# A change to a kernel

A Trainium2 kernel in raw Bass. Each change is traced through the code before it is run; then its result is given, and at the end why.

## The inputs

From the reference program:

~~~python
D_MODEL = 1024
BATCH = 1
SEQ = 256
DEPTH = 2
HEAD_DIM = 64
HEADS_A = 8
HEADS_B = 8
HEADS_C = 8
WIDTH = HEADS_A * HEAD_DIM
N_BRANCH = 3
ROPE_DIM = HEAD_DIM // 4
ROPE_THETA = 500000.0
MOBA_BLOCK = 256
MOBA_TOPK = 3
MOBA_Q_CHUNK = 32
IDX_HEADS = 8
IDX_DIM = 64
DSA_TOPK_MAX = 256
Q_BLOCK = 128
RMS_EPS = 1e-6
SECTION_SIZES = (
    WIDTH, WIDTH, WIDTH, WIDTH,
    WIDTH, WIDTH, WIDTH, WIDTH,
    WIDTH, WIDTH, WIDTH, WIDTH,
    IDX_HEADS * IDX_DIM, IDX_DIM, IDX_HEADS,
    HEADS_C,
    N_BRANCH * D_MODEL,
)
D_IN = sum(SECTION_SIZES)
SPLIT_POINTS = tuple(int(v) for v in np.cumsum(SECTION_SIZES)[:-1])
GRID_W = 64
CTX_LEN = 256
N_FOURIER_GROUPS = 4
FOURIER_GROUP_DIM = D_MODEL // 8
FOURIER_WIDTH = N_FOURIER_GROUPS * FOURIER_GROUP_DIM
N_SGU_HEADS = 4
SGU_HEAD_DIM = D_MODEL // 8
SGU_WIDTH = N_SGU_HEADS * SGU_HEAD_DIM
CHUNK = 128
EVEN_IN_WIDTH = FOURIER_WIDTH + 2 * SGU_WIDTH
EVEN_OUT_WIDTH = FOURIER_WIDTH + SGU_WIDTH
NA_HEADS = 16
def setup_inputs(seed=0):
    out = dict(first_inputs(seed))
    for name, value in second_inputs(seed + 1).items():
        if name != "x":
            out[name + "_2"] = value
    return out
def setup_inputs(seed=0):
    import zlib
    import numpy as np
    out = dict(_drawn_inputs(seed))
    spreads = {}
    factors = {'norm_gain': 3.842,
     'even_b_s_2': 3.418,
     'odd_q_g_2': 8.0,
     'odd_k_g_2': 8.0,
     'odd_rpb_2': 38.052,
     'ffn_conv_b_2': 8.0}
    for name, (base, spread) in spreads.items():
        noise = np.random.default_rng([zlib.crc32(name.encode()), seed]).standard_normal(out[name].shape)
        drawn = base * np.exp(spread * noise) if base else spread * noise
        out[name] = __import__('jax').numpy.asarray(drawn.astype(out[name].dtype))
    for name, factor in factors.items():
        out[name] = (out[name] * factor).astype(out[name].dtype)
    return out
~~~

## The kernel

This version passes the check below. Parts that the changes do not touch are left out, as marked.

~~~python
from contextlib import ExitStack
import numpy as np
import concourse.bass as bass
from concourse import mybir
F32 = mybir.dt.float32
F32R = mybir.dt.float32r
ALU = mybir.AluOpType
ACT = mybir.ActivationFunctionType
AX = mybir.AxisListType
P = 128
D = 1024
KC = D // P
SEQ = 256
CTX = 256
DEPTH = 2
# ... lines 16 to 28 left out
TOPK = 64
DMA_SCRATCH = 16 * 1024
SBUF_BYTES = 224 * 1024
SLOTS = 4
UNIT = 2048
# ... lines 34 to 47 stand in the diff
_n = 0
for _name, _count in (("norm_gain", 16), ("final_gain", 8), ("norm1", 16), ("norm2", 16), ("conv_w", 132),
                      ("conv_b", 44), ("c", 8), ("c_ctx", 8), ("q_g", 1), ("k_g", 1), ("pad", 6), ("ada_b", 96)):
    ROWS[_name] = _n
    _n += _count
VROWS = 384
assert _n <= VROWS
def constants():
    t = {}
    i = np.arange(P)
    t["ident"] = np.eye(P, dtype=np.float32)
    inv = np.power(np.float32(500000.0), -np.arange(0, 16, 2, dtype=np.float32) / np.float32(16))
    ang = np.arange(SEQ, dtype=np.float32)[:, None] * inv[None, :].astype(np.float32)
# ... lines 61 to 106 left out
        self.layer = 0
    def step(self, *names):
        self.count[self.part] += 1
        for name in names:
            self.names[(self.part, name)] = self.count[self.part]
        return 1
# ... lines 113 to 130 left out
    def at(self, name, before=False):
        if before and self.part == "layer":
            return self.layer * self.total("layer") + (self.total("start") + self.known.get(("layer", name), 0))
        for part in (self.part, "layer", "start"):
            if (part, name) in self.known and not (before and part == "end"):
                return self.value(part, self.known[(part, name)])
        assert not self.known, name
        return 1
# ... lines 139 to 154 left out
BATCHES = [(x, qt, hg) for x in "iabc" for qt in range(2) for hg in range(2)]
TURNS = {2 * k + 6: k for k in range(4, len(BATCHES))}
TURN_AT = {k: (6, 11) if k in (7, 15) else (3, 9) for k in TURNS.values()}
def layer_order():
    order, ada = [], [0]
# ... lines 160 to 163 left out
    for n, (kind, i) in enumerate(layer_units()):
# ... lines 165 to 174 left out
        if n >= 4 and n % 2 == 0:
            if k < len(BATCHES):
                order.append(("scores", k))
            if 4 <= k - 1 < len(BATCHES):
                order.append(("values", k - 1))
# ... lines 180 to 185 stand in the diff
            order += [("small turn",), ("h", 0), ("log f",), ("rope", "ki")]
        if n == 3:
            order.append(("csum",))
        if n in (3, 5):
            order.append(("rope", {3: "qa", 5: "ka"}[n]))
# ... lines 191 to 218 left out
UNITS = [(kind, i) for what, *rest in ORDER if what == "unit" for kind, i in [rest]]
# ... lines 220 to 234 left out
    order = [("final root",), ("second root",)]
# ... lines 236 to 240 left out
        order.extend((what, NORM[kind], c, s) for c in chunks for what in ("squares", "sums"))
# ... lines 242 to 385 left out
def program(nc, ins, out, known):
    with ExitStack() as ctx:
        at = [DMA_SCRATCH]
        def sb(name, shape, dt=F32, offset=None):
            size = 4 * int(np.prod(shape[1:]))
            if offset is None:
                offset = at[0]
                at[0] += (size + 31) // 32 * 32
            return nc.alloc_sbuf_tensor_at(name, shape, dt, offset=offset)
        def bank(name, shape):
            return ctx.enter_context(nc.psum_tensor(name, shape, F32))
        def sem(name):
            return ctx.enter_context(nc.semaphore(name))
# ... lines 399 to 401 left out
        ada_raw = sb("ada_raw", [P, UNIT])
        ident = sb("ident", [P, P])
        ones = sb("ones", [P, P])
        vec = sb("vec", [P, VROWS])
        mod = sb("mod", [P, DEPTH, 48, 2])
# ... lines 407 to 422 left out
        qk = [sb(f"qk{s}", [P, 8, SEQ]) for s in range(2)]
# ... lines 424 to 430 left out
        scaled = sb("scaled", [P, 4, SEQ])
        probs_at = at[0]
        probs = [sb(f"probs{s}", [P, 4, SEQ]) for s in range(2)]
        probs_t = sb("probs_t", [P, 2, 4, P])
        gates = [t[:, :, :].rearrange("p (a b) t -> p a b t", a=2)[:, i, :, :] for t in (scaled, probs[0]) for i in range(2)]
        rope = sb("rope", [P, 2, SEQ])
        causal = sb("causal", [P, 2, SEQ])
        upto = sb("upto", [P, 2, SEQ])
        picked = sb("picked", [P, 2, SEQ])
        isc = sb("isc", [P, SEQ])
        csum_t = sb("csum_t", [P, SEQ], F32R)
        logf = sb("logf", [P, 2, P])
        small_at = at[0]
        w_small = sb("w_small", [P, KC, 80])
        w_small_lo = sb("w_small_lo", [P, KC, 80], F32R, offset=small_at)
# ... lines 446 to 454 left out
        add_parts = sb("add_parts", [P, 2 * PACK])
        s_cols = sb("s_cols", [P, KC, S_AT + 32])
        token_rstd1 = sb("token_rstd1", [P, 2])
        fbias = sb("fbias", [P, DEPTH, 8])
# ... lines 459 to 461 left out
        f_min = sb("f_min", [P, 2, 8])
        f_log = sb("f_log", [P, 2, 8])
        csum_q = sb("csum_q", [P, 2, 8])
        negmax = sb("negmax", [P, 2, 4])
# ... lines 466 to 475 stand in the diff
        c_t_at = at[0]
        c_t = sb("c_t", [P, KC, CTX])
        root_at = at[0]
        m_root = sb("m_root", [P, 512])
# ... lines 480 to 484 left out
        assert h2_hi_at % 512 == 448
# ... lines 486 to 528 left out
        out_sb = sb("out_sb", [P, 2, D], offset=h2_at)
        c_in = sb("c_in", [P, 2, D], offset=f_hi_at)
        c_n = sb("c_n", [P, 2, D], offset=f_hi_at + 8192)
        last_sq = sb("last_sq", [P, 8, SEQ], offset=f_lo_at)
        y_sq = sb("y_sq", [P, 2, 2, SEQ], offset=f_lo_at + 8192)
        used2 = max(used2, area + 16384)
        late_raw = (ada_raw, sb("late_raw", [P, UNIT], offset=h2_at))
        s_row = sb("s_row", [P, 2, D], offset=h2_at + 8192)
# ... lines 537 to 542 stand in the diff
        banks_g = bank("banks_g", [P, BANKS, 512])
        bank_g = [banks_g[:, i, :] for i in range(BANKS)]
        bank_s = bank("bank_s", [P, 4, SEQ])
        bank_t = bank("bank_t", [P, 4, P])
        bank_o = bank("bank_o", [P, 512])
        bank_m = bank("bank_m", [P, 512])
# ... lines 549 to 554 stand in the diff
        x_loaded = [sem(f"x_loaded{n}") for n in range(2)]
        half_loaded, half_lo = sem("half_loaded"), sem("half_lo")
        consts_loaded, rope_loaded = sem("consts_loaded"), sem("rope_loaded")
        small_loaded = sem("small_loaded")
        stored = sem("stored")
        ctx_loaded = [sem(f"ctx_loaded{t}") for t in range(2)]
        end_loaded = sem("end_loaded")
        ctx_ready, ctx_turned, ctx_h, ctx_split = (sem(n) for n in ("ctx_ready", "ctx_turned", "ctx_h", "ctx_split"))
        ctx_high = sem("ctx_high")
        odd_loaded = sem("odd_loaded")
        bias_loaded = [sem(f"bias_loaded{n}") for n in range(3)]
        dve_start = sem("dve_start")
        x_gained, x_squared, first_lo = sem("x_gained"), sem("x_squared"), sem("first_lo")
        sp_passed, dve_passed, pe_passed = sem("sp_passed"), sem("dve_passed"), sem("pe_passed")
        pe_, act_, dve_, pool_ = (Steps(known.get(n)) for n in ("pe", "act", "dve", "pool"))
        every = (pe_, act_, dve_, pool_)
        def enter(part, layer=0):
# ... lines 572 to 590 left out
        FINISH = ((0, 4), (4, 7), (7, KC))
        def finish_bank(n, t):
            flat = [bank_s[:, 2 * t_:2 * t_ + 2, :].rearrange("p a b -> p (a b)") for t_ in range(2)]
            flat += [bank_o[:, :], bank_t[:, :, :].rearrange("p a b -> p (a b)")]
            c0, c1 = FINISH[n]
# ... lines 596 to 620 left out
        def _(sp):
# ... lines 622 to 624 left out
            sp.dma_start(vec_in, ins["vectors"].rearrange("(a p) f -> p a f", p=P)).then_inc(vec_loaded, 16)
# ... lines 626 to 629 left out
            for layer in range(DEPTH):
# ... lines 631 to 634 left out
                for u, (kind, i) in enumerate(UNITS):
                    before = (u - SLOTS) % len(UNITS)
                    if layer or u >= SLOTS:
                        sp.wait_ge(pe_steps, pe_.at(f"unit{before}", before=u < SLOTS))
                        sp.sem_inc(sp_passed, 1)
# ... lines 640 to 645 left out
                    else:
                        dst = slot.rearrange("p (c n) -> p c n", c=KC)
                        if kind == "out":
                            src = ins["w_out"][layer:layer + 1].rearrange("l (c p) n -> (l p) c n", p=P)[
# ... lines 650 to 653 left out
                            src = columns(Q_IDX0 + i * 256, 256)
                        else:
                            section = "abc".index(kind[1]) * 4 + "qkvg".index(kind[0])
                            src = columns(section * WIDTH + i * 256, 256)
                    if (layer, u) == (0, 0):
# ... lines 659 to 664 stand in the diff
                            sp.wait_ge(pe_steps, pe_.at("values15"))
                        sp.dma_start(c_in[:, t, :], ins["ctx"][0, t * P:t * P + P, :]).then_inc(ctx_loaded[t], 16)
                    if u == (1 if layer else 2):
                        if layer:
                            sp.wait_ge(pe_steps, pe_.at("small", before=True))
                        sp.dma_start(w_small[:, :, :], columns(K_IDX0, 80)).then_inc(small_loaded, 16)
                    if (layer, u) == (0, 2):
                        for dst, src in ((rope[:, :, :], ins["rope"]), (pick[:, :], ins["pick"]),
                                         (fbias[:, :, :].rearrange("p l h -> p (l h)"),
                                          ins["forget_bias"].rearrange("(o l) h -> o (l h)", o=1
                                                                       ).to_broadcast([P, DEPTH * 8]))):
                            sp.dma_start(dst, src).then_inc(rope_loaded, 16)
                    if (layer, u) == (0, 3):
                        for dst, src in ((upto[:, :, :], ins["upto"]), (causal[:, :, :], ins["causal"]),
                                         (add_parts[:, :], ins["add_parts"])):
# ... lines 680 to 687 stand in the diff
            enter("end")
            for u, (kind, i) in enumerate(END_UNITS):
                if u >= SLOTS:
                    sp.wait_ge(pe_steps, pe_.at(f"unit{u - SLOTS}"))
                else:
                    sp.wait_ge(pe_steps, pe_.at(f"unit{len(UNITS) + u - SLOTS}", before=True))
                if u in LATE_LOAD:
# ... lines 695 to 701 stand in the diff
                                     ).then_inc(s_loaded, 16)
                    elif n > 1:
                        sp.wait_ge(dve_steps, dve_.at(f"late ada{LATE[n - 2]}"))
                    sp.dma_start(late_raw[n % 2][:, :].rearrange("p (m k) -> p m k", m=2),
                                 ins["ada_t"][256 * t:256 * t + 256, :].rearrange("(m p) k -> p m k", p=P)
# ... lines 707 to 709 left out
                if kind in ("up0", "up1"):
                    src = ins["w_up"][int(kind[2])].rearrange("(c p) (g n) -> p c g n", p=P, g=2)
                    for gv in range(2):
                        sp.dma_start(slot.rearrange("p (c g n) -> p c g n", c=KC, g=2)[:, :, gv, :],
# ... lines 714 to 720 left out
                else:
                    dst = slot.rearrange("p (c n) -> p c n", c=KC)
                    name, c0 = {"f": ("even_in", 0), "u": ("even_in", 512), "vs": ("even_in", 1024),
# ... lines 724 to 726 left out
                sp.dma_start(dst, src).then_inc(raw_loaded[u % SLOTS], 16)
                if u == 2:
                    sp.dma_start(w_s[:, :, :], ins["w_s"].rearrange("g p q -> p g q")).then_inc(end_loaded, 16)
# ... lines 730 to 732 left out
                    sp.dma_start(dft_c[:, :], ins["dft_c"]).then_inc(end_loaded, 16)
                    sp.dma_start(dft_t[:, :, :, :], ins["dft_t"]).then_inc(end_loaded, 16)
            for n, (c0, c1) in enumerate(FINISH):
                cols = slice(c0 * P, c1 * P)
                sp.wait_ge(act_steps, act_.at(f"out{n}"))
                sp.dma_start(out.rearrange("o (t p) f -> p (o t) f", p=P)[:, :, cols], out_sb[:, :, cols]
                             ).then_inc(stored, 16)
            sp.wait_ge(stored, 16 * len(FINISH))
        @block.tensor
        def _(pe):
            enter("start")
            pe.sem_inc(pe_steps, pe_.total("layer") or 1)
# ... lines 745 to 752 left out
            last.then_inc(pe_steps, pe_.step("vec turned"))
# ... lines 754 to 763 left out
            def sum_squares(layer):
                if layer == 0:
                    pe.wait_ge(act_steps, act_.at("vec"))
# ... lines 767 to 769 left out
                pe.wait_ge(dve_steps, dve_.at("gated15", before=True))
# ... lines 771 to 777 left out
            def turn(k, kt):
                pe.wait_ge(dve_steps, dve_.at(f"probs{k}"))
                if (k, kt) == (4, 0):
                    pe.wait_ge(act_steps, act_.at(f"turned15 {BATCHES[15][1]}", before=True))
# ... lines 782 to 790 left out
            for layer in range(DEPTH):
# ... lines 792 to 795 left out
                for what, *arg in ORDER:
                    if what == "unit":
# ... lines 798 to 812 left out
                        for j in range(2 if kind == "branch" else 1):
# ... lines 814 to 819 left out
                            else:
                                pe.wait_ge(act_steps, act_.at(f"empty{b3}", before=k < BANKS))
# ... lines 822 to 860 left out
                    elif what == "ada":
# ... lines 862 to 864 left out
                        pe.wait_ge(ada_loaded, layer * (16 * PACK) + 16 * (i + 1))
                        pe.sem_inc(pe_passed, 1)
                        k = JOBS[("ada", i, 0)]
                        b3 = (k - BANKS) % len(JOBS)
                        if evacuator(JOB_AT[b3][0]) == "dve":
                            pe.wait_ge(dve_steps, dve_.at(f"empty{b3}", before=k < BANKS))
                        else:
                            pe.wait_ge(act_steps, act_.at(f"empty{b3}", before=k < BANKS))
# ... lines 873 to 879 left out
                        last.then_inc(pe_steps, pe_.step(f"ada{i}"))
                    elif what == "ctx turn" and layer == DEPTH - 1:
                        b, = arg
                        if b == 0:
                            pe.wait_ge(ctx_ready, 8)
                            pe.wait_ge(dve_steps, dve_.at("masked15"))
                            pe.wait_ge(act_steps, act_.at(f"turned15 {BATCHES[15][1]}"))
                            pe.wait_ge(dve_steps, dve_.at("mod now"))
# ... lines 888 to 892 left out
                    elif what == "ada turn":
                        i, = arg
                        pe.wait_ge(pool_steps, pool_.at(f"ada sum{PACK * (i + 1) - 1}"))
                        if i == 0:
                            pe.wait_ge(consts_loaded, 16 * CONSTS)
                            pe.wait_ge(dve_steps, dve_.at("mod now", before=True))
# ... lines 899 to 905 left out
                        last.then_inc(pe_steps, pe_.step(f"ada turn{i}"))
# ... lines 907 to 1091 left out
            def finish(n):
                c0, c1 = FINISH[n]
# ... lines 1094 to 1403 left out
        def _(act):
            enter("start")
            act.sem_inc(act_steps, act_.total("layer") or 1)
            act.dma_start(ident[:, :], ins["ident"]).then_inc(vec_loaded, 16)
# ... lines 1408 to 1412 left out
            act.wait_ge(pe_steps, pe_.at("vec turned"))
            nc.scalar.activation(vec[:, :].rearrange("p (a b) -> p a b", a=3), bank_t[:, 0:3, :], ACT.Copy
                                 ).then_inc(act_steps, act_.step("vec"))
# ... lines 1416 to 1442 left out
            for layer in range(DEPTH):
                enter("layer", layer)
                act_.again()
                def high(u):
# ... lines 1447 to 1450 left out
                    act.wait_ge(pe_steps, pe_.at(f"unit{(u - SLOTS) % len(UNITS)}", before=AHEAD <= u < SLOTS))
# ... lines 1452 to 1458 left out
                for what, *arg in ORDER:
                    if what == "unit":
# ... lines 1461 to 1464 left out
                            high(u + AHEAD)
                        if u in TURNS and BATCHES[TURNS[u]][1]:
                            turned_out(TURNS[u], 1)
                        for j in range(2 if kind == "branch" else 1):
# ... lines 1469 to 1474 stand in the diff
                                    act.wait_ge(pe_steps, pe_.at("scores3" if kind == "qb" else "scores7"))
                                c = (0 if kind[0] == "q" else 4) + 2 * i
                                dst = qk[SETS[kind[1]]][:, c:c + 2, :]
                            elif kind[0] == "v":
# ... lines 1479 to 1505 left out
                    elif what == "ada":
                        i, = arg
                        act.wait_ge(pe_steps, pe_.at(f"ada{i}"))
                        dst = ada_row[:, :]
                        if i == 0:
                            act.wait_ge(pe_steps, pe_.at("ada turn0", before=True))
                            dst = ada_sum[:, :]
                        elif i != 1:
                            act.wait_ge(pool_steps, pool_.at(f"ada sum{i - 1}"))
# ... lines 1515 to 1520 stand in the diff
                        if layer < DEPTH - 1:
                            squares(i)
                        else:
                            nc.scalar.activation(last_sq[:, 2 * i:2 * i + 2, :], x_t[:, 2 * i:2 * i + 2, :], ACT.Square
# ... lines 1525 to 1527 left out
                    elif what == "x gain":
                        i, = arg
                        act.wait_ge(dve_steps, dve_.at(f"empty{JOBS[('out', i, 0)]}"))
                        if layer == DEPTH - 1 and i >= 2:
# ... lines 1532 to 1546 left out
                    elif what == "ctx prep" and layer == DEPTH - 1:
                        i, = arg
                        if i == 0:
                            act.wait_ge(dve_steps, dve_.at("gated15"))
                            for t in range(2):
                                act.wait_ge(ctx_loaded[t], 16)
                                nc.scalar.activation(c_n[:, t, :], c_in[:, t, :], ACT.Square,
                                                     accum_out=token_root[:, 2 + t:3 + t]).then_inc(ctx_ready, 1)
# ... lines 1555 to 1563 left out
                    elif what == "sumsq":
# ... lines 1565 to 1568 left out
                        nc.scalar.activation(token_root1[:, :], bank_o[:, SUM_COL:SUM_COL + 2] if layer else
                                             token_root1[:, :], ACT.Sqrt,
                                             scale=1.0 / D, bias=eps[:, 0:1]).then_inc(act_steps, act_.step("root"))
                        act.wait_ge(small_loaded, layer * 16 + 16)
                        act.wait_ge(pe_steps, pe_.at("small", before=True))
                        act.wait_ge(pool_steps, pool_.at(f"ada sum{PACK - 1}", before=True))
                        nc.scalar.activation(w_small_hi[:, :, :], w_small[:, :, :], ACT.Copy
                                             ).then_inc(act_steps, act_.step("small hi"))
# ... lines 1577 to 1580 left out
                    elif what == "h":
# ... lines 1582 to 1584 left out
                        if half == 0:
                            act.wait_ge(pe_steps, pe_.at(f"unit{len(UNITS) - 1}", before=True))
                        nc.scalar.activation(h_hi[:, c, :], h[:, c, :], ACT.Copy
                                             ).then_inc(act_steps, act_.step(f"h hi{half}"))
                    elif what == "small":
                        act.wait_ge(pe_steps, pe_.at("small"))
                        act.wait_ge(dve_steps, dve_.at("picked", before=True))
                        nc.scalar.activation(small_rows, bank_m[0:80, 0:SEQ], ACT.Copy
                                             ).then_inc(act_steps, act_.step("small rows"))
                    elif what == "small turn":
                        act.wait_ge(pe_steps, pe_.at("small turn"))
# ... lines 1596 to 1609 left out
                    elif what == "scores":
# ... lines 1611 to 1620 left out
                        else:
                            act.wait_ge(dve_steps, dve_.at(f"negmax{k}"))
                            for s in range(4):
                                last = nc.scalar.activation(pb[:, s, 0:nk], pb[:, s, 0:nk], ACT.Exp,
                                                            bias=negmax[:, k % 2, s:s + 1],
                                                            accum_out=rowsum[:, k % 2, s:s + 1])
# ... lines 1627 to 1643 left out
            def high(u):
                n = size(END_UNITS[u][0])
                act.wait_ge(raw_loaded[u % SLOTS], end_value[u])
                act.wait_ge(pe_steps, pe_.at(f"unit{len(UNITS) - SLOTS + u if u < SLOTS else u - SLOTS}",
                                             before=u < SLOTS))
# ... lines 1649 to 1676 left out
            for what, *arg in END:
# ... lines 1678 to 1694 left out
                elif what == "x norm":
                    c, = arg
                    act.wait_ge(dve_steps, dve_.at(f"x norm{c}"))
                    nc.scalar.activation(h2_hi[:, c, 0:SEQ], h2[:, c, 0:SEQ], ACT.Identity,
                                         bias=mod[:, 0, mod_col(0) + c, 0:1]).then_inc(act_steps, act_.step(f"x hi2 {c}"))
# ... lines 1700 to 1903 left out
                elif what == "finish":
                    n, = arg
                    c0, c1 = FINISH[n]
# ... lines 1907 to 1917 left out
        def _(pool):
            enter("start")
            pool.sem_inc(pool_steps, pool_.total("layer") or 1)
# ... lines 1921 to 1925 left out
            for layer in range(DEPTH):
                enter("layer", layer)
                pool_.again()
                before = "rope r"
                for what, *arg in ORDER:
# ... lines 1931 to 1951 left out
                    before = "rope " + x
# ... lines 1953 to 1970 left out
        def _(dve):
            enter("start")
            dve.sem_inc(dve_steps, dve_.total("layer") or 1)
# ... lines 1974 to 2013 left out
            for layer in range(DEPTH):
# ... lines 2015 to 2038 left out
                for what, *arg in ORDER:
                    if what == "unit":
# ... lines 2041 to 2046 left out
                        for j in range(2 if kind == "branch" else 1):
# ... lines 2048 to 2065 left out
                            elif kind == "out":
                                own()
                                nc.vector.tensor_tensor(x_t[:, 2 * i:2 * i + 2, :], gb, x_t[:, 2 * i:2 * i + 2, :],
                                                        ALU.add).then_inc(dve_steps, dve_.step(f"empty{k}"))
                            else:
                                gg = g[SETS[kind[1]]][:, 2 * i:2 * i + 2, :]
                                dve.wait_ge(act_steps, act_.at(f"tanh{k}"))
                                nc.vector.scalar_tensor_tensor(gg, gg, 1.0, gb, ALU.add, ALU.mult).then_inc(
# ... lines 2074 to 2098 left out
                    elif what == "ctx prep" and layer == DEPTH - 1 and arg[0] == 1:
# ... lines 2100 to 2102 left out
                        nc.vector.scalar_tensor_tensor(
                            m_gain[:, :, :], mod[:, 0, mod_col(1):mod_col(1) + KC, :], 1.0,
                            vec[:, n:n + KC].rearrange("p (c o) -> p c o", o=1).to_broadcast([P, KC, 2]),
                            ALU.add, ALU.mult).then_inc(ctx_ready, 1)
# ... lines 2107 to 2113 left out
                    elif what == "sumsq":
# ... lines 2115 to 2117 left out
                        dve.wait_ge(act_steps, act_.at("small hi"))
                        nc.vector.tensor_tensor(w_small_lo[:, :, :], w_small[:, :, :], w_small_hi[:, :, :].bitcast(F32),
                                                ALU.subtract).then_inc(dve_steps, dve_.step("small lo"))
# ... lines 2121 to 2144 left out
                    elif what == "small turn":
                        dve.wait_ge(pe_steps, pe_.at("small turn"))
# ... lines 2147 to 2150 left out
                        for t in range(2):
# ... lines 2152 to 2154 left out
                            nc.vector.scalar_tensor_tensor(w_f[:, t, 8:16], wf[:, t, 8:16], token_rstd1[:, t:t + 1],
                                                           fbias_now[:, :], ALU.mult, ALU.add).then_inc(
# ... lines 2157 to 2194 left out
                    elif what == "scores":
# ... lines 2196 to 2199 left out
                        if x == "i":
                            dve.wait_ge(act_steps, act_.at(f"relu{k}"))
                            for s in range(4):
# ... lines 2203 to 2207 left out
                                else:
                                    nc.vector.scalar_tensor_tensor(isc[:, 0:nk], pb[:, s, 0:nk], w_f[:, qt, hh:hh + 1],
                                                                   isc[:, 0:nk], ALU.mult, ALU.add).then_inc(
                                        dve_steps, dve_.step(f"index{k}"))
                            if hg == 1:
                                own()
                                nc.vector.scalar_tensor_tensor(work[:, 0:nk], causal[:, qt, 0:nk], FILL / NEG,
                                                               isc[:, 0:nk], ALU.mult, ALU.add).then_inc(
                                    dve_steps, dve_.step("ranked"))
                        else:
# ... lines 2218 to 2220 left out
                            nc.vector.scalar_tensor_tensor(pb[:, :, 0:nk], bank_s[:, :, 0:nk], SCALE, mask,
                                                           ALU.mult, ALU.add).then_inc(dve_steps,
# ... lines 2223 to 2243 left out
                    elif what == "topk":
# ... lines 2245 to 2254 left out
                        if r == 3:
# ... lines 2256 to 2259 left out
                            nc.vector.scalar_tensor_tensor(picked[:, qt, 0:nk], work[:, 0:nk], -NEG,
                                                           causal[:, qt, 0:nk], ALU.mult, ALU.add).then_inc(
# ... lines 2262 to 2272 left out
                    elif what == "o low":
                        k, = arg
                        x, qt, hg = BATCHES[k]
                        t = slice(qt * P, qt * P + P)
                        dve.wait_ge(act_steps, act_.at(f"o hi{k}"))
                        c = 4 * "abc".index(x) + 2 * hg
# ... lines 2279 to 2284 stand in the diff
                        of = slice(2 * PACK * layer, 2 * PACK * (layer + 1))
                        bias_ = vec[:, ROWS["ada_b"] + 2 * PACK * layer:ROWS["ada_b"] + 2 * PACK * (layer + 1)]
                        nc.vector.tensor_tensor(
                            mod[:, :, :, :].rearrange("p l c s -> p (l c) s")[:, of, :].rearrange(
                                "p (u m) s -> p m u s", m=2),
                            bank_m[:, ADA_COL:ADA_COL + 4 * PACK].rearrange("p (m u s) -> p m u s", m=2, s=2),
                            bias_.rearrange("p (u m o) -> p m u o", m=2, o=1).to_broadcast([P, 2, PACK, 2]),
                            ALU.add).then_inc(dve_steps, dve_.step("mod now"))
# ... lines 2293 to 2302 left out
            def gain_all(tag):
# ... lines 2304 to 2307 left out
                nc.vector.scalar_tensor_tensor(
                    m_gain[:, :, 0:ns], mod[:, ly, mod_col(3 * w + 1):mod_col(3 * w + 1) + KC, 0:ns], 1.0,
                    vec[:, col:col + KC].rearrange("p (c o) -> p c o", o=1).to_broadcast([P, KC, ns]),
                    ALU.add, ALU.mult).then_inc(dve_steps, dve_.step("m gain"))
# ... lines 2312 to 2349 left out
            for what, *arg in END:
                if what in ("ahead", "ahead lo"):
                    low(END_U[tuple(arg)])
                elif what == "late ada":
# ... lines 2354 to 2356 left out
                    if n == 0:
                        dve.wait_ge(act_steps, act_.at("s row"))
                    w = late_raw[n % 2][:, :].rearrange("p (m k) -> p m k", m=2)
                    for s_ in range(2 if t < 8 else 1):
                        for m in range(2):
                            own()
                            nc.vector.scalar_tensor_tensor(late_all[:, :], w[:, m, :], 1.0, s_row[:, s_, :], ALU.mult,
                                                           ALU.mult, accum_out=late_sum[:, s_, 2 * t + m:2 * t + m + 1]
                                                           ).then_inc(dve_steps, dve_.step(f"late ada{t}"))
                elif what == "late mod":
# ... lines 2367 to 2370 left out
                    nc.vector.tensor_tensor(mod[:, 1, of, 0], late_sum[:, 0, of], vec[:, b0 + 24 * n:b0 + 24 * n + 24],
                                            ALU.add).then_inc(dve_steps, dve_.step(f"late mod{n}"))
# ... lines 2373 to 2377 left out
                elif what == "part" and arg[0] != "vs":
# ... lines 2379 to 2382 left out
                    for m in range(2 if kind == "eo" else 1):
# ... lines 2384 to 2386 left out
                        nc.vector.scalar_tensor_tensor(xs, end_bank(k)[:, m * SEQ:m * SEQ + SEQ], gate, xs,
                                                       ALU.mult, ALU.add).then_inc(dve_steps, dve_.step(f"empty{k}"))
# ... lines 2389 to 2410 left out
                elif what == "x split":
                    c, = arg
                    dve.wait_ge(act_steps, act_.at(f"x hi2 {c}"))
                    nc.vector.scalar_tensor_tensor(h2_lo[:, c, 0:SEQ], h2[:, c, 0:SEQ],
                                                   mod[:, 0, mod_col(0) + c, 0:1], h2_hi[:, c, 0:SEQ].bitcast(F32),
                                                   ALU.add, ALU.subtract).then_inc(dve_steps, dve_.step(f"x split{c}"))
# ... lines 2417 to 2422 left out
                elif what == "unit":
# ... lines 2424 to 2435 left out
                    if up:
# ... lines 2437 to 2440 left out
                        for tap, to, of in ((0, slice(1, SEQ), slice(0, SEQ - 1)), (2, slice(0, SEQ - 1), slice(1, SEQ))):
                            own()
                            nc.vector.scalar_tensor_tensor(cv[:, :, to], gb[:, :, of], conv_col(ly, tap, i),
                                                           cv[:, :, to], ALU.mult, ALU.add).then_inc(
# ... lines 2445 to 2449 left out
                    for j in range(end_jobs(kind, i)):
# ... lines 2451 to 2465 left out
                        for m, s_, src in todo:
                            xs = x_streams[s_][:, m, :]
                            nc.vector.scalar_tensor_tensor(xs, src, mod[:, ly, part + m, s_:s_ + 1], xs,
                                                           ALU.mult, ALU.add).then_inc(dve_steps,
# ... lines 2470 to 2474 left out
                elif what == "sums":
# ... lines 2476 to 2479 left out
                    if c:
                        own()
                        t = slice(s_ * SEQ, s_ * SEQ + SEQ)
                        nc.vector.tensor_tensor(h2[:, 0, t], h2[:, 0, t], h2[:, c, t], ALU.add).then_inc(
# ... lines 2484 to 2490 left out
                elif what == "chunk":
# ... lines 2492 to 2502 left out
                    else:
                        nc.vector.scalar_tensor_tensor(h2_lo[:, c, t], h2[:, c, t], shift, h2_hi[:, c, t].bitcast(F32),
                                                       ALU.add, ALU.subtract).then_inc(
# ... lines 2506 to 2516 left out
                elif what == "v norm":
# ... lines 2518 to 2521 left out
                    nc.vector.tensor_reduce(v_sum[:, :], v_sq[:, :, :].rearrange("p t (g c) -> p (t g) c", g=4), AX.X,
                                            ALU.add).then_inc(dve_steps, dve_.step("v sum"))
# ... lines 2524 to 2561 left out
                elif what == "qk spread":
                    x, half = arg
                    nt = SEQ if x == "q" else 512
                    for c in range(4 * half, 4 * half + 4):
# ... lines 2566 to 2569 left out
                        nc.vector.scalar_tensor_tensor(dst, dst, vec[:, n:n + 1], src, ALU.mult, ALU.mult).then_inc(
                            dve_steps, dve_.step(f"normed{x}{c}"))
                elif what == "near scores":
# ... lines 2573 to 2578 left out
                    nc.vector.tensor_tensor(sbk[:, :, 0:SEQ], sbk[:, :, 0:SEQ], backwards(bt), ALU.add).then_inc(
# ... lines 2580 to 2601 left out
def vectors(inputs):
    parts = [inputs["norm_gain"], inputs["final_gain"], inputs["norm1_g_2"], inputs["norm2_g_2"],
             inputs["ffn_conv_w_2"], inputs["ffn_conv_b_2"], inputs["c_2"], inputs["c_ctx_2"],
             inputs["odd_q_g_2"], inputs["odd_q_g_2"], inputs["odd_k_g_2"], inputs["odd_k_g_2"],
             np.zeros(6 * P, np.float32), inputs["ada_b_2"]]
    flat = np.concatenate([np.asarray(a).reshape(-1) for a in parts])
    return np.concatenate([flat, np.zeros(VROWS * P - flat.size, np.float32)]).reshape(VROWS, P)
def kernel(**inputs):
    import concourse.bacc as bacc
    from concourse.bass_utils import run_bass_kernel_spmd as run
    arrays = {name: np.ascontiguousarray(inputs[key]) for name, key in (
        ("x", "x"), ("w_in", "w_in"), ("w_branch", "w_branch"), ("w_out", "w_out"), ("forget_bias", "forget_bias"),
        ("ada_w", "ada_w_2"), ("ctx", "ctx_2"), ("w_up", "ffn_w_up_2"), ("w_down", "ffn_w_down_2"))}
    for name, key in (("even_in", "even_w_in_2"), ("even_out", "even_w_out_2"), ("w_s", "even_w_s_2"),
                      ("b_s", "even_b_s_2"), ("qkv", "odd_w_qkv_2"), ("odd_out", "odd_w_o_2")):
        arrays[name] = np.ascontiguousarray(inputs[key][0])
# ... lines 2618 to 2623 stand in the diff
    def build(known):
        nc = bacc.Bacc("TRN2", target_bir_lowering=False, num_devices=1)
        ins = {n: nc.dram_tensor(n, a.shape, mybir.dt.from_np(a.dtype), kind="ExternalInput").ap()
               for n, a in arrays.items()}
        out = nc.dram_tensor("out", (1, SEQ, D), F32, kind="ExternalOutput").ap()
        return nc, program(nc, ins, out, known)
    nc, known = build({})
    nc, again = build(known)
    assert known == again
    r = run(nc, [arrays], core_ids=[0])
    return r.results[0]["out"]
~~~

## The check

Each version is built for the chip and then run in the instruction-level simulator with its race detector on. The run must end, and the outputs must be finite and agree with the reference within bounds. A version can fail by a data race, a semaphore race, a deadlock, NaN or inf, wrong values, a read of memory that it has not written, or a refusal by the build. The simulator fills memory that was never written with NaN and refuses most reads of bytes that still belong to an earlier tile.

## Change 1, to the kernel above

~~~diff
--- before.py
+++ after.py
@@ -34,14 +34,16 @@
 BANKS = 3
 ADA_COL = 256
 SUM_COL = 384
-ADA_AT = (2, 4, 6, 8, 10, 12, 14, 16, 18, 20, 22, 28)
+ADA_AT = (2, 4, 6, 8, 10, 12, 14, 16, 18)
 PACK = len(ADA_AT)
 MOD_UNITS = 24
+ROW_UNITS = MOD_UNITS // DEPTH - PACK
+ROWS_AT = {37: (0, 1, 2), 38: (3,), 39: (4, 5), 40: (6, 7, 8), 41: (9,), 42: (10, 11)}
 LATE_AT = {("up0", 3 + n): 8 + n for n in range(8)}
 LATE_AT.update({("down0", n): 16 + n // 2 if n % 2 else n // 2 for n in range(8)})
 LATE_AT.update({("up0", 11 + n): 20 + n // 2 if n % 2 else 4 + n // 2 for n in range(8)})
 LATE = tuple(LATE_AT.values())
-assert sorted(LATE) == list(range(MOD_UNITS)) and DEPTH * PACK == MOD_UNITS
+assert sorted(LATE) == list(range(MOD_UNITS))
 S_AT = 2 * (PACK - 1)
 AHEAD = 2
 ROWS = {}
@@ -180,6 +182,9 @@
         if n >= 5 and n % 2 == 1:
             if 4 <= k - 1 < len(BATCHES):
                 order.append(("o low", k - 1))
+        if n == 36:
+            order.append(("row s",))
+        order.extend(("row", p) for p in ROWS_AT.get(n, ()))
         if n == 1:
             order += [("spread",), ("small",), ("rope", "qi")]
         if n == 2:
@@ -466,10 +471,11 @@
         rowsum = sb("rowsum", [P, 2, 4])
         rowinv = sb("rowinv", [P, 4])
         top8 = sb("top8", [P, 8])
-        at[0] += 448
+        at[0] += 448 + 224
         s_f = sb("s_f", [P, 2, KC])
         token_r = sb("token_r", [P, 2, 4])
         fg_gain = sb("fg_gain", [P, KC])
+        row_sum = sb("row_sum", [P, 2, 2 * ROW_UNITS])
         kept = at[0]
         used1 = at[0]
         at[0] = base
@@ -537,6 +543,9 @@
         late_all = sb("late_all", [P, D], offset=area + 8192)
         late_sum = sb("late_sum", [P, 2, 48], offset=area + 12288)
         assert used2 <= kept - 128, (used2, kept)
+        s_rows = qk[1][:, :, :].rearrange("p c t -> p (c t)").rearrange("p (s k) -> p s k", s=2)
+        row_all = probs[1][:, :, :].rearrange("p c t -> p (c t)")
+        row_raw = (ada_raw[:, :], qk[0][:, :, :].rearrange("p c t -> p (c t)"), ada_raw[:, :])
         x_in = h[:, :, :].rearrange("p c t -> p (c t)").rearrange("p (t f) -> p t f", t=2)
         vec_in = qk[0][:, 0:2, :].rearrange("p a b -> p (a b)")[:, 0:VROWS].rearrange("p (a b) -> p a b", a=3)
         assert used1 <= SBUF_BYTES, used1
@@ -549,6 +558,7 @@
         pe_steps, act_steps, dve_steps, pool_steps = (sem(f"{n}_steps") for n in ("pe", "act", "dve", "pool"))
         raw_loaded = [sem(f"raw_loaded{s}") for s in range(SLOTS)]
         ada_loaded = sem("ada_loaded")
+        row_loaded, s_rows_loaded = sem("row_loaded"), sem("s_rows_loaded")
         late_loaded = (sem("late_loaded0"), sem("late_loaded1"))
         s_loaded = sem("s_loaded")
         vec_loaded = sem("vec_loaded")
@@ -659,6 +669,23 @@
                         sp.dma_start(dst[:, 0:KC // 2, :], src[:, 0:KC // 2, :]).then_inc(half_loaded, 16)
                         dst, src = dst[:, KC // 2:KC, :], src[:, KC // 2:KC, :]
                     sp.dma_start(dst, src).then_inc(raw_loaded[u % SLOTS], 16)
+                    for r, at_u in enumerate((24, 39, 42)):
+                        if u == at_u:
+                            if r:
+                                sp.wait_ge(pe_steps, pe_.at("scores15"))
+                            if r == 2:
+                                sp.wait_ge(dve_steps, dve_.at("row 3"))
+                            else:
+                                sp.wait_ge(pe_steps, pe_.at(f"ada{PACK - 1}"))
+                            row0 = 256 * (ROW_UNITS * layer + r)
+                            sp.dma_start(row_raw[r].rearrange("p (m k) -> p m k", m=2),
+                                         ins["ada_rows"][row0:row0 + 256, :].rearrange("(m p) k -> p m k", p=P)
+                                         ).then_inc(row_loaded, 16)
+                    if u == 31:
+                        sp.wait_ge(pe_steps, pe_.at("scores11"))
+                        c_row = ins["vectors"][ROWS["c"]:ROWS["c"] + 16, :].rearrange("(o a) p -> o (a p)", o=1)
+                        sp.dma_start(s_rows.rearrange("p s k -> p (s k)"), c_row.to_broadcast([P, 2 * D])
+                                     ).then_inc(s_rows_loaded, 16)
                     if u in (40, 41) and layer == DEPTH - 1:
                         t = u - 40
                         if t == 0:
@@ -680,8 +707,11 @@
                             sp.dma_start(dst, src).then_inc(consts_loaded, 16)
                     for n, slot_n in enumerate(ADA_AT):
                         if u == (3 if (layer, n) == (0, 0) else min(slot_n + 2, len(UNITS) - 1)):
-                            if layer or n:
-                                sp.wait_ge(pe_steps, pe_.at(f"ada{(n - 1) % PACK}", before=n == 0))
+                            if n:
+                                sp.wait_ge(pe_steps, pe_.at(f"ada{n - 1}"))
+                                sp.sem_inc(sp_passed, 1)
+                            elif layer:
+                                sp.wait_ge(dve_steps, dve_.at(f"row {4 * ROW_UNITS - 1}", before=True))
                                 sp.sem_inc(sp_passed, 1)
                             sp.dma_start(ada_raw[:, :].rearrange("p (c n) -> p c n", c=KC),
                                          ada_columns(*divmod(layer * PACK + n, MOD_UNITS))).then_inc(ada_loaded, 16)
@@ -695,7 +725,7 @@
                     t = LATE_LOAD[u]
                     n = LATE.index(t)
                     if n == 0:
-                        sp.wait_ge(pe_steps, pe_.at(f"ada{PACK - 1}", before=True))
+                        sp.wait_ge(dve_steps, dve_.at(f"row {4 * ROW_UNITS - 1}", before=True))
                         sp.wait_ge(dve_steps, dve_.at(f"h2 lo011 {KC - 1}"))
                         c_row = ins["vectors"][ROWS["c"]:ROWS["c"] + 16, :].rearrange("(o a) p -> o (a p)", o=1)
                         sp.dma_start(s_row[:, :, :].rearrange("p s k -> p (s k)"), c_row.to_broadcast([P, 2 * D])
@@ -1469,6 +1499,8 @@
                             k = JOBS[(kind, i, j)]
                             gb = bank_g[k % BANKS][:, :].rearrange("p (m t) -> p m t", m=2)
                             if kind == "qi":
+                                if i == 0:
+                                    act.wait_ge(dve_steps, dve_.at(f"row {4 * ROW_UNITS - 1}", before=True))
                                 dst = qk[1][:, 2 * i:2 * i + 2, :]
                             elif kind[0] == "q" or kind[0] == "k":
                                 if i == 0 and kind in ("qb", "qc"):
@@ -1515,6 +1547,9 @@
                         k = JOBS[("ada", i, 0)]
                         nc.scalar.activation(dst, bank_g[k % BANKS][:, 0:256], ACT.Copy
                                              ).then_inc(act_steps, act_.step(f"empty{k}", f"ada row{i}"))
+                    elif what == "row s":
+                        act.wait_ge(s_rows_loaded, 16 * (layer + 1))
+                        nc.scalar.activation(s_rows, s_rows, ACT.Silu).then_inc(act_steps, act_.step("row s"))
                     elif what == "squares":
                         i, = arg
                         act.wait_ge(dve_steps, dve_.at(f"empty{JOBS[('out', i, 0)]}"))
@@ -2279,6 +2314,27 @@
                         nc.vector.tensor_tensor(o_lo[:, c:c + 2, t], o_gated[:, k % 2, :, :],
                                                 o_hi[:, c:c + 2, t].bitcast(F32), ALU.subtract
                                                 ).then_inc(dve_steps, dve_.step(f"o lo{k}"))
+                    elif what == "row":
+                        p_, = arg
+                        r, m, s_ = p_ // 4, p_ % 4 // 2, p_ % 2
+                        if p_ == 0:
+                            dve.wait_ge(act_steps, act_.at("row s"))
+                            dve.wait_ge(pe_steps, pe_.at(f"turn15 {BATCHES[15][1]}"))
+                        if p_ % 4 == 0:
+                            dve.wait_ge(row_loaded, 16 * (ROW_UNITS * layer + r + 1))
+                        w = row_raw[r].rearrange("p (m k) -> p m k", m=2)
+                        own()
+                        nc.vector.scalar_tensor_tensor(row_all, w[:, m, :], 1.0, s_rows[:, s_, :], ALU.mult,
+                                                       ALU.mult, accum_out=row_sum[:, s_, 2 * r + m:2 * r + m + 1]
+                                                       ).then_inc(dve_steps, dve_.step(f"row {p_}"))
+                        if p_ == 4 * ROW_UNITS - 1:
+                            c0 = 2 * PACK * DEPTH + 2 * ROW_UNITS * layer
+                            bias_ = vec[:, ROWS["ada_b"] + c0:ROWS["ada_b"] + c0 + 2 * ROW_UNITS]
+                            own()
+                            nc.vector.tensor_tensor(
+                                mod[:, 0, c0:c0 + 2 * ROW_UNITS, :].rearrange("p c s -> p s c"), row_sum[:, :, :],
+                                bias_.rearrange("p (o c) -> p o c", o=1).to_broadcast([P, 2, 2 * ROW_UNITS]), ALU.add
+                            ).then_inc(dve_steps, dve_.step("row mod"))
                     elif what == "ada turn":
                         i, = arg
                         dve.wait_ge(pe_steps, pe_.at(f"ada turn{i}"))
@@ -2618,6 +2674,7 @@
     rpb = np.asarray(inputs["odd_rpb_2"])[0, :, ::-1, ::-1]
     rows = np.stack([rpb[:, 4 + r:8 + r, :] for r in range(4)])
     arrays["rpb"] = np.concatenate([np.zeros(48, np.float32), rows.reshape(-1), np.zeros(64, np.float32)])
+    arrays["ada_rows"] = np.ascontiguousarray(np.asarray(inputs["ada_w_2"])[0].T[256 * DEPTH * PACK:])
     arrays["ada_t"] = np.ascontiguousarray(np.asarray(inputs["ada_w_2"])[1].T)
     arrays["vectors"] = vectors(inputs)
     arrays.update(constants())
~~~

### Trace

1. The hunks in order.
- Constants: `ADA_AT` drops from 12 to 9 entries, so `PACK`=9, `ROW_UNITS`=24//2-9=3, and `S_AT` goes from 22 to 16. `ROWS_AT` places parts 0..11 at units 37..42.
- `layer_order`: adds "row s" at n=36 and the "row" entries.
- SBUF: padding grows by 224 bytes, and `row_sum` [P,2,6] is new.
- Aliases: `s_rows` on qk[1], `row_all` on probs[1], `row_raw` on ada_raw, qk[0], ada_raw.
- Semaphores: `row_loaded` and `s_rows_loaded`.
- SP: row loads at u=24, 39, 42; `s_rows` load at u=31; the guard on the first ada load of a layer changes; so does the guard on the first late load.
- ACT: a wait on row 11 at "qi" 0, and a Silu over `s_rows`.
- DVE: twelve products with `accum_out`, then "row mod".
- Host: the array `ada_rows`.

2. Indices. PE columns now cover units 0..17, which is 4608 columns. `ada_rows` starts at 256*2*9=4608 and leaves 1536 rows, six units. Layer 0 reads rows 0..767 and layer 1 reads 768..1535. `c0`=36+6*layer gives mod columns 36..41 and 42..47. "mod now" writes 0..17, then 18..35. All 48 columns are covered once. The bias slice is 256+36..., within the 96 ada_b rows. For p_=11, r=2, m=1, s_=1 and the `row_sum` column is 5, in bounds.

3. Shapes. `row_raw[r]` has 2048 fp32 per partition, split into m=2 by 1024. `s_rows` is 8*256=2048, split 2 by 1024. `row_all` is 4*256=1024. All operands are fp32 in SBUF over 128 partitions, and the product has the same form as the existing "late ada". The final add has [P,2,6] on all three sides. ACTIVATE offers Silu. Legal.

4. Space. `s_cols` shrinks by 8*6*4=192 bytes; `add_parts` goes from 96 to 72 bytes and still pads to 96. Padding adds 224 and `row_sum` takes 64. `s_f` therefore moves up by 32, and the printed growth is 96 bytes. The full total and `base` are in lines left out, so the sum cannot be formed. `used2 <= kept - 128` now admits a 64-byte overlap with `s_f`, because `row_sum` lies under `kept`. However, `used2` was at most the old `s_f` start, and `s_f` moved up, so an unchanged `used2` does not reach it.

5. Is qk[1] free at u=31? Its users are index batches 0..3 and branch b, batches 8..11, since "qb" waits for `scores3`. The load waits for `scores11`. The next layer's first writer, "qi" 0 on ACT, waits for the previous layer's `row 11`. This alias is ordered at both ends.

6. Is qk[0] free at u=39? Branch c reads it until `scores15`, and the SP line `sp.wait_ge(pe_steps, pe_.at("scores15"))` covers that. The next layer's "qa" follows "qi" on ACT, whose wait covers rows 4..7. Closed against that writer.

7. ada_raw. r=0 waits for `ada8` (slot 18, loaded at u=20). r=2 waits for `row 3`, the last reader of r=0. The next layer's ada load waits for `row 11`. The write-after-read order holds.

8. probs[1] is last read by the turn of batch 15. DVE waits for `turn15 1` before row 0. The next layer's ACT writes to probs follow the "qi" wait. Closed by those two lines.

9. Deadlock? `TURNS` gives turn 15 at unit 36, so scores15 falls near unit 34. SP at u=39 waits for unit 35 and scores15, both earlier than DVE's row 4 at n=39. SP at u=42 waits for unit 38 and `row 3`, which DVE issues at n=38. `row 3` needs the u=24 load, the u=31 load, turn 15 and what DVE waits for before it. No cycle appears.

10. `row_loaded` counts. In layer 0, DVE waits for 16 at row 0, 32 at row 4 and 48 at row 8. Three DMAs each add 16 to this one semaphore. Can r=1 be in flight while the wait for 16 is still open? r=1 is issued at u=39 after `unit35` and `scores15` on PE. DVE's wait for 16 stands at row 0, n=37, after `turn15 1`. Neither PE step depends on row 0, and nothing makes SP wait for r=0 to land. r=0's increments and r=1's are therefore unordered relative to that wait.

11. Does sharing the SP queue close it? The Trainium skill's "DMA: Bandwidth & Descriptors" says completion is not FIFO per issuing engine, and that two in-flight DMAs sharing a semaphore can satisfy a threshold before the earlier one has landed. r=0 has a long lead, from u=24 to u=39, but that is timing rather than an edge. Both loads use 128 partitions, so sixteen engines count separately. The suspicion stands.

12. r=1 and r=2 pose the same question. r=2 is issued after `unit38` and `row 3`. Row 3 comes after the wait for 16 but before the wait for 32 at row 4. r=2 may thus be in flight before DVE passes 32; whether r=1 has landed by then does not show in the printed lines. Here the issues are only three units apart. If r=1 has not landed by then, DVE could also read qk[0] while the DMA writes it.

13. Comparison with the older loads. `ada_loaded` is one semaphore, but each load n waits for PE's `ada{n-1}`, which itself follows PE's wait for the preceding load. `late_loaded` has two semaphores by parity, and the next use waits for the matching late product. `ctx_loaded` has one per tile. The new row loads have neither the chain nor the separate semaphores.

14. Across layers: layer 1's r=0 follows ada loads gated on `row 11`, so 64 is met only by its own load. `s_rows_loaded` has one load per layer, and layer 1's comes after layer 0's Silu through that same chain. Both are clean.

15. c_in in layer 1 is loaded from u=40 after `values15`, and ACT writes c_n from it. Whether they lie over qk, probs[1] or ada_raw depends on `base` and `f_hi_at`, which are left out. The place of "ada turn" in ORDER is also left out.

16. Weighing. Arithmetic, shapes, aliases and progress hold in the printed lines. The suspicion is the shared `row_loaded`: the waits for 16 and 32 may each be met by a later load's increments, in both layers. A detector working on ordering should report a semaphore race, first at row 0 or row 4. Wrong values from stale rows are less likely, since the loads usually land early. The forecast is a semaphore race; the remaining doubt is whether the detector treats DMAs on one queue as ordered.

Verdict before the run: it fails with a semaphore race (chance of passing: 27 in 100).

### Result

The version passed the check. It also gave the right result on a Trainium2 chip.

## Why change 1 passed

A near version failed with a data race:

~~~text
RaceCondition: Single-core race (core 0)
WRITE(row_raw_176) without proper synchronization with prior op READ(ada_row_93) which is Pool instruction #24, but this WRITE is only synchronized with Pool instructions through #23. The current op is SDMA packets on HWDGE queue of SP (qSPDynamicHW) engines 0,1,2,3,4,5,6,7,8,9,10,11,12,13,14,15 (#64 on engine 0).
Prior Instruction I-16872 :  PL TensorTensor wait:S[pool_steps]>=31 out=[dt.float32@ada_sum_100_set:[[256, 128], [1, 256]]] in=[dt.float32@ada_sum_100_set:[[256, 128], [1, 256]], dt.float32@ada_row_93_set:[[256, 128], [1, 256]]] op=AluOpType.add  update:S[pool_steps]++1
[cut]
~~~

From that version to this one (the hunks that bear on the fault; 2 others are left out):

~~~diff
--- before.py
+++ after.py
@@ -442,5 +442,4 @@
         causal = sb("causal", [P, 2, SEQ])
         upto = sb("upto", [P, 2, SEQ])
-        picked_at = at[0]
         picked = sb("picked", [P, 2, SEQ])
         isc = sb("isc", [P, SEQ])
@@ -547,5 +546,5 @@
         s_rows = qk[1][:, :, :].rearrange("p c t -> p (c t)").rearrange("p (s k) -> p s k", s=2)
         row_all = probs[1][:, :, :].rearrange("p c t -> p (c t)")
-        row_raw = (ada_raw[:, :], qk[0][:, :, :].rearrange("p c t -> p (c t)"), sb("row_raw", [P, UNIT], offset=picked_at)[:, :])
+        row_raw = (ada_raw[:, :], qk[0][:, :, :].rearrange("p c t -> p (c t)"), ada_raw[:, :])
         x_in = h[:, :, :].rearrange("p c t -> p (c t)").rearrange("p (t f) -> p t f", t=2)
         vec_in = qk[0][:, 0:2, :].rearrange("p a b -> p (a b)")[:, 0:VROWS].rearrange("p (a b) -> p a b", a=3)
@@ -671,8 +670,10 @@
                         dst, src = dst[:, KC // 2:KC, :], src[:, KC // 2:KC, :]
                     sp.dma_start(dst, src).then_inc(raw_loaded[u % SLOTS], 16)
-                    for r, at_u in enumerate((24, 39, 40)):
+                    for r, at_u in enumerate((24, 39, 42)):
                         if u == at_u:
                             if r:
                                 sp.wait_ge(pe_steps, pe_.at("scores15"))
+                            if r == 2:
+                                sp.wait_ge(dve_steps, dve_.at("row 3"))
                             else:
                                 sp.wait_ge(pe_steps, pe_.at(f"ada{PACK - 1}"))
~~~

The place most exposed is the third row buffer. Here `row_raw[2]` is `ada_raw`, which DVE reads for rows 0 to 3 and SP then overwrites at u=42. The line `sp.wait_ge(dve_steps, dve_.at("row 3"))` orders that write after the last reader. PE's ada reads ended before r=0, through the wait for `ada8`. The next layer's ada load waits for row 11.

The near version put the third buffer at `picked_at`, 8192 bytes long. `picked`, `isc`, `csum_t`, `logf` and `w_small` fill 2048+1024+1024+1024+2560=7680 bytes, so its last 512 reach the next buffers. The message names `ada_row` as overlapped. A Pool TensorTensor adding `ada_row` into `ada_sum`, Pool #24, was still unordered, because SP's waits there, the slot wait and `scores15`, covered Pool only through #23. The alias on `ada_raw` removes that overlap.

On the count, r=0 is complete before r=1 is issued. SP waits for `unit35`, whose weight load followed r=0 on the same rings. By the skill's DMA page each engine's increment lands only after its earlier writes. For r=1 against r=2 the wait for `row 3` does the same: DVE issues it after waiting for `hi40`, and so after unit 40's weight load, which followed r=1 on the same rings. The checker accepts these DMAs of one queue on one semaphore, because each is issued only after the one before it is known complete. The chip run was right too.

The trace in hindsight. Step 10 went wrong: "nothing makes SP wait for r=0 to land". It looked only for a wait on `row_loaded` or row 0. SP's slot wait at u=39 is `pe_.at("unit35")`. That unit consumed a weight load queued after r=0, and the strongly ordered increments on the same 16 engines carry r=0 with it, assuming that load also used all 16. Step 11 therefore called a real edge mere timing, and step 16 was wrong on the wait for 16. Step 13 is false for the same pair: the slot wait for `unit35` is a chain between r=0 and r=1.

What step 12 left open is closed too: at u=42 SP waits for `unit38`, whose load preceded r=1, and for row 3, which DVE issues after waiting for `hi40`, and so after unit 40's load, queued behind r=1 on the same rings. The forecast missed both chains. Steps 5 to 8 closed the alias risks that they named correctly; step 7 named the guard that mattered.

To carry over. When several DMAs of one queue share a semaphore, check whether a consumer wait on a later 16-engine DMA of that queue already proves the earlier one landed. When a load is aliased onto other buffers, add up its bytes and list the readers on every engine, Pool included.
